# A change to a kernel

A Trainium2 kernel in Tile. Each change is traced through the code before it is run; then its result is given, and at the end why.

## The inputs

From the reference program:

~~~python
D_MODEL = 1024
BATCH = 1
SEQ = 512
DEPTH = 1
GLA_HEADS = 4
GLA_DK = 64
GLA_DV = 128
GLA_LOWRANK = 16
GLA_TAU = 16.0
GLA_CHUNK = 64
MOBA_HEADS = 8
MOBA_DH = 64
MOBA_BLOCK = 256
MOBA_TOPK = 3
MOBA_QCHUNK = 128
REL_BUCKETS = 32
REL_MAX_DIST = 128
MEM_LEN = 256
MEM_HEADS = 4
MEM_DH = 128
N_GROUPS = 4
EXPERTS_PER_GROUP = 8
N_EXPERTS = N_GROUPS * EXPERTS_PER_GROUP
TOPK_IN_GROUP = 2
D_EXPERT = 512
MOE_BLOCK = 128
EPS = 1e-6
GLA_QK = GLA_HEADS * GLA_DK
GLA_V = GLA_HEADS * GLA_DV
MOBA_W = MOBA_HEADS * MOBA_DH
MEM_W = MEM_HEADS * MEM_DH
IN_SPLITS = (GLA_QK, GLA_QK, GLA_V, GLA_V, GLA_LOWRANK, MOBA_W, MOBA_W, MOBA_W, D_MODEL, D_MODEL)
D_IN = sum(IN_SPLITS)
SPLIT_POINTS = tuple(sum(IN_SPLITS[:i + 1]) for i in range(len(IN_SPLITS) - 1))
kernel_name = 'hybrid_gla_moba_hmoe_block'
_drawn_inputs = setup_inputs
def setup_inputs(seed: int = 0) -> dict:
    key = jax.random.key(seed)
    ks = jax.random.split(key, 26)
    f32 = jnp.float32
    L = DEPTH
    def nrm(k, shape, scale):
        return jax.random.normal(k, shape, f32) * scale
    def gain(k, shape):
        return 1.0 + 0.02 * jax.random.normal(k, shape, f32)
    return {
        'x': nrm(ks[0], (BATCH, SEQ, D_MODEL), 1.0),
        'mem': nrm(ks[1], (BATCH, MEM_LEN, D_MODEL), 1.0),
        'g_mem': gain(ks[2], (D_MODEL,)),
        'rel_bias': nrm(ks[3], (REL_BUCKETS, MOBA_HEADS), 0.5),
        'g_mix': gain(ks[4], (L, D_MODEL)),
        'w_in': nrm(ks[5], (L, D_MODEL, D_IN), D_MODEL ** -0.5),
        'w_alpha_up': nrm(ks[6], (L, GLA_LOWRANK, GLA_QK), GLA_LOWRANK ** -0.5),
        'b_alpha': nrm(ks[7], (L, GLA_QK), 0.1),
        'g_gla_head': gain(ks[8], (L, GLA_HEADS, GLA_DV)),
        'w_proj_gla': nrm(ks[9], (L, GLA_V, D_MODEL), GLA_V ** -0.5),
        'w_proj_moba': nrm(ks[10], (L, MOBA_W, D_MODEL), MOBA_W ** -0.5),
        'w_out': nrm(ks[11], (L, D_MODEL, D_MODEL), D_MODEL ** -0.5),
        'g_cross': gain(ks[12], (L, D_MODEL)),
        'w_cq': nrm(ks[13], (L, D_MODEL, MEM_W), D_MODEL ** -0.5),
        'w_ckv': nrm(ks[14], (L, D_MODEL, 2 * MEM_W), D_MODEL ** -0.5),
        'w_co': nrm(ks[15], (L, MEM_W, D_MODEL), MEM_W ** -0.5),
        'g_moe': gain(ks[16], (L, D_MODEL)),
        'w_router_group': nrm(ks[17], (L, D_MODEL, N_GROUPS), D_MODEL ** -0.5),
        'b_router_group': nrm(ks[18], (L, N_GROUPS), 0.01),
        'w_router_expert': nrm(ks[19], (L, D_MODEL, N_EXPERTS), D_MODEL ** -0.5),
        'b_router_expert': nrm(ks[20], (L, N_EXPERTS), 0.01),
        'w_exp_gate': nrm(ks[21], (L, N_EXPERTS, D_MODEL, D_EXPERT), D_MODEL ** -0.5),
        'w_exp_up': nrm(ks[22], (L, N_EXPERTS, D_MODEL, D_EXPERT), D_MODEL ** -0.5),
        'w_exp_down': nrm(ks[23], (L, N_EXPERTS, D_EXPERT, D_MODEL), D_EXPERT ** -0.5),
        'g_final': gain(ks[24], (D_MODEL,)),
    }
def setup_inputs(seed=0):
    import zlib
    import numpy as np
    out = dict(_drawn_inputs(seed))
    spreads = {}
    factors = {'g_mem': 6.391,
     'g_gla_head': 3.826,
     'g_cross': 8.0,
     'b_router_group': 22.688,
     'b_router_expert': 26.8,
     'g_final': 8.145,
     'g_moe': 8.0}
    for name, (base, spread) in spreads.items():
        noise = np.random.default_rng([zlib.crc32(name.encode()), seed]).standard_normal(out[name].shape)
        drawn = base * np.exp(spread * noise) if base else spread * noise
        out[name] = __import__('jax').numpy.asarray(drawn.astype(out[name].dtype))
    for name, factor in factors.items():
        out[name] = (out[name] * factor).astype(out[name].dtype)
    return out
~~~

## The kernel

This version passes the check below. Parts that the changes do not touch are left out, as marked.

~~~python
import math
from contextlib import ExitStack
from itertools import islice
import numpy as np
import concourse.bass as bass
import concourse.tile as tile
from concourse import mybir
from concourse._compat import with_exitstack
F32 = mybir.dt.float32
F32R = mybir.dt.float32r
BF16 = mybir.dt.bfloat16
I16 = mybir.dt.int16
I32 = mybir.dt.int32
U8 = mybir.dt.uint8
U32 = mybir.dt.uint32
AF = mybir.ActivationFunctionType
ALU = mybir.AluOpType
AX = mybir.AxisListType
P = 128
T = 512
NT = T // P
D = 1024
KD = D // P
NE = 32
CAP = 64
ESTR = 512
NX = (2 * T) // CAP
MASKED = -1.0e30
LOWEST = -3.0e38
EPS = 1e-6
def _t5_buckets():
    n = np.arange(256)
    nf = np.maximum(n, 1).astype(np.float32)
    large = 16 + (np.log(nf / np.float32(16)) / np.float32(math.log(8.0)) * np.float32(16)).astype(np.int32)
    large = np.minimum(large, 31)
    return np.where(n < 16, n, large)
def _shape_constants():
# ... lines 38 to 42 left out
    row = np.concatenate([jcode, e512, np.arange(NE, dtype=np.float32), np.arange(NX, dtype=np.float32)])
    keep = np.concatenate(
        [np.eye(P, dtype=np.float32), np.tile(row, (P, 1)), (ESTR * (p // CAP) + p % CAP).astype(np.float32)[:, None]], axis=1
# ... lines 46 to 53 left out
C_KEEP, C_EARLY = _shape_constants()
def bcast_rows(ap, n):
    return bass.AP(tensor=ap.tensor, offset=ap.offset, ap=[[0, P], [1, n]])
@with_exitstack
def block_kernel(ctx, tc, x, mem, g_mem, rel_bias, g_mix, w_in, w_alpha_up, b_alpha, g_gla_head, w_proj_gla,
# ... lines 59 to 62 left out
    V, S, G, PE, SY = nc.vector, nc.scalar, nc.gpsimd, nc.tensor, nc.sync
# ... lines 64 to 67 left out
    cp = ctx.enter_context(tc.tile_pool(name="cp", bufs=1))
    bp = ctx.enter_context(tc.tile_pool(name="bp", bufs=NB))
    mp = ctx.enter_context(tc.tile_pool(name="mp", bufs=MB))
    sp = ctx.enter_context(tc.tile_pool(name="sp", bufs=4))
    pp = ctx.enter_context(tc.tile_pool(name="pp", bufs=8, space=bass.MemoryType.PSUM))
    dp = ctx.enter_context(tc.tile_pool(name="dp", bufs=1, space=bass.MemoryType.DRAM))
    ctx.enter_context(tc.manual_schedule(engines=MANUAL))
    def blk(name, shape, dt=F32):
        return bp.tile([P] + list(shape), dt, tag="b", name=name)
    def med(name, shape, dt=F32, parts=P):
        return mp.tile([parts] + list(shape), dt, tag="m", name=name)
    def small(name, shape, dt=F32):
        few = math.prod(shape) <= 8
        return sp.tile([P] + list(shape), dt, tag="few" if few else f"s_{name}", name=name, bufs=NS if few else 1)
    def ps(name, shape, parts=P):
        return pp.tile([parts] + list(shape), F32, tag="p", name=name)
    def cut(b):
        at = [0]
        def take(shape, dt=F32):
            size = math.prod(shape) * mybir.dt.size(dt) // 4
            o, at[0] = at[0], at[0] + size
            ap = b[:, o:at[0]]
            if dt != F32:
                ap = ap.bitcast(dt)
            return ap.rearrange("p (a b) -> p a b", b=shape[-1]) if len(shape) > 1 else ap
        return take
    def rows2(name, n, w=T, dt=F32):
        per = 1024 // w
        b = [blk(f"{name}{i}", [per, w], dt) for i in range(-(-n // per))]
        return [b[k // per][:, k % per, :] for k in range(n)]
    def hilo(name, n=KD, w=T):
        return rows2(name + "h", n, w, F32R), rows2(name + "l", n, w, F32R)
    def f(ap):
        return ap.bitcast(F32)
    def mm3(o, lh, ll, rh, rl, first, last):
        PE.matmul(o, lh, rh, start=first, stop=False)
        PE.matmul(o, lh, rl, start=False, stop=False)
        PE.matmul(o, ll, rh, start=False, stop=last)
    def mm(o, l, r, first=True, last=True, **kw):
        PE.matmul(o, l, r, start=first, stop=last, **kw)
    def tcol(t):
        return slice(t * P, (t + 1) * P)
    marks = set()
    def weave(main, fill):
        for req in main:
            if isinstance(req, str):
                while req not in marks:
                    next(fill)
            else:
                while req > 0:
                    step = next(fill, None)
                    if step is None:
                        break
                    req -= step
    def drain(*gens):
        for g in gens:
            for _ in g:
                pass
    def steps(g, n):
        for _ in range(n):
            next(g, None)
    plan, loaded, ready, used = [], [], [], [0]
    def wview(w):
        return w.rearrange("(k p) n -> p k n", p=P)
    def add_feat(w, c0, nt):
        for i in range(nt):
            plan.append((wview(w)[:, :, c0 + i * P:c0 + (i + 1) * P], KD, P))
    def add_rows(w, c0, n, kparts=(4, 4)):
        kk = 0
        for kn in kparts:
            plan.append((wview(w)[:, kk:kk + kn, c0:c0 + n], kn, n))
            kk += kn
# ... lines 140 to 160 left out
    def split(hi, lo, src, eng=V):
        S.activation(hi, src, AF.Copy)
        eng.tensor_tensor(lo, src, f(hi), op=ALU.subtract)
    def wload(n):
        while len(loaded) < min(n, len(plan)):
            src, k, w = plan[len(loaded)]
            raw = blk("wraw", [k, w])
            SY.dma_start(raw, src)
            loaded.append(raw)
    def wsplit(n, eng=V):
        wload(n)
        while len(ready) < min(n, len(plan)):
            _, k, w = plan[len(ready)]
            hi, lo = blk("whi", [k, w], F32R), blk("wlo", [k, w], F32R)
            split(hi, lo, loaded[len(ready)], eng)
            ready.append((hi, lo))
    def wnext(k, n):
        i = used[0]
        assert plan[i][1:] == (k, n), (i, plan[i][1:], k, n)
        used[0] += 1
        wload(i + 1 + AHEAD)
        wsplit(i + 1 + SAHEAD)
        return ready[i]
    keep = cp.tile([P, C_KEEP.shape[1]], F32, name="keep")
    x_in = [blk(f"xi{t}", [D]) for t in range(NT)]
    g_row = bp.tile([1, D], F32, tag="b", name="g_row")
# ... lines 187 to 196 left out
    ident = keep[:, 0:128]
# ... lines 198 to 211 left out
    neghalf = cp.tile([P, 4], F32, name="neghalf")
    ones_c = cp.tile([P, 1], BF16, name="ones_c")
# ... lines 214 to 220 left out
    gmask = first([4, P], U8)
    def keep_warm(n):
        o = ps("warm", [P])
        for _ in range(n):
            mm(o, ones_b, ones_b)
# ... lines 226 to 246 left out
    def norm_rows(rows, gain):
        return scaled_rows(rows, rms_scale(rows), gain)
    def scaled_rows(rows, r, gain):
        xr = blk("xr", [D])
        V.scalar_tensor_tensor(xr, rows, r, gain, op0=ALU.mult, op1=ALU.mult)
        return xr
    class Feat:
        def __init__(self, name, n=KD, w=T):
            self.per = 1024 // w
            self.hb = [blk(f"{name}h{i}", [self.per, w], F32R) for i in range(n // self.per)]
            self.lb = [blk(f"{name}l{i}", [self.per, w], F32R) for i in range(n // self.per)]
            self.hi = [self.hb[k // self.per][:, k % self.per, :] for k in range(n)]
            self.lo = [self.lb[k // self.per][:, k % self.per, :] for k in range(n)]
        def put(self, k0, cols, src):
            parts = [((k0 + j) // self.per, src[:, j:j + self.per, :]) for j in range(0, src.shape[1], self.per)]
            for b, part in parts:
                S.activation(self.hb[b][:, :, cols], part, AF.Copy)
            for b, part in parts:
                V.tensor_tensor(self.lb[b][:, :, cols], part, f(self.hb[b][:, :, cols]), op=ALU.subtract)
    def to_feat(xr, dst, t, between=lambda: None):
        for h in range(2):
            if h:
                between()
            t_ps = ps("tps", [4, P])
            for j in range(4):
                PE.transpose(t_ps[:, j, :], xr[:, (4 * h + j) * P:(4 * h + j + 1) * P], ident)
            dst.put(4 * h, tcol(t), t_ps)
    def feat(o, wh, wl, xh, xl, us=0.65):
        nk = len(xh)
        for k in range(nk):
            mm3(o, wh[:, k, :], wl[:, k, :], xh[k], xl[k], k == 0, k == nk - 1)
            yield us
    def in_feat(n, evac, src, mark=None, w=T):
        for i in range(n):
            wh, wl = wnext(KD, P)
            o = ps("fo", [w])
            yield from feat(o, wh, wl, src.hi, src.lo, 0.65 * w / T)
            evac(i, o)
        marks.add(mark)
# ... lines 286 to 300 left out
    rg, vg, qk = rows2("rg", NT), rows2("vg", NT), rows2("qk", 4)
# ... lines 302 to 305 left out
    V.tensor_tensor_reduce(out=junk[:, 1], in0=x_in[0][:, 512:], in1=x_in[0][:, 512:], scale=1.0 / D, scalar=EPS,
                           op0=ALU.mult, op1=ALU.add, accum_out=ssq[:, 1:2])
# ... lines 308 to 319 left out
    def between():
        r1.append(rms_scale(x_in[1]))
        wsplit(2)
# ... lines 323 to 360 left out
    tbd = dp.tile([8, P, 384], F32, name="tbd")
    tbias = []
    def load_bias():
        SY.dma_start(tbd, tb.rearrange("h (a u) -> h a u", a=1).to_broadcast([8, P, 384]))
        tbias.extend(rows2("tbias", 8, 256))
        tap = tbd[:, :, :]
        for h in range(8):
            SY.dma_start(tbias[h], bass.AP(tensor=tap.tensor, offset=tap.offset + 127 + P * 384 * h,
                                           ap=[[383, P], [1, 256]]))
# ... lines 370 to 388 left out
    def queries(i, o):
        rows = rows2(f"qm{i}", 2, dt=F32R)
        for a, own in enumerate(halves):
            S.activation(rows[a][own], o[own], AF.Copy, scale=0.125)
        for a, own in enumerate(halves):
            V.scalar_tensor_tensor(rows[a][halves[1 - a]], o[own], 0.125, f(rows[a][own]), op0=ALU.mult,
                                   op1=ALU.subtract)
            qmT.append(rows[a])
    def project():
        yield from in_feat(2, lambda i, o: S.activation(qk[2 + i], o, AF.Copy), hT)
        yield from in_feat(2, lambda i, o: S.activation(qk[i], o, AF.Copy, scale=0.125), hT, mark="qk")
        yield from in_rows(lambda t, o: S.activation(vg[t], o, AF.Copy), hT, mark="v")
        yield from in_feat(4, keys, hT)
        yield from in_feat(4, queries, hT)
        vm.extend(rows2("vm", NT))
        yield from in_rows(lambda t, o: S.activation(vm[t], o, AF.Copy), hT)
    gla_out = []
    def gla():
        at_ps = ps("at_ps", [T], parts=16)
        for t in range(NT):
            PE.transpose(at_ps[:, tcol(t)], alr[:, t, :], ident)
        alrT = med("alrT", [T], parts=17)
        G.memset(alrT, 1.0)
        V.tensor_copy(alrT[0:16, :], at_ps)
        ghb = med("ghb", [512])
        SY.dma_start(ghb, bcast_rows(g_gla_head, 512))
        yield 2.0
        loga = blk("loga", [NT, 256])
        zz, ab = [], []
        for i in range(2):
            z_ps = ps("z_ps", [2, 256])
            for j in range(2):
                mm(z_ps[:, j, :], alrT[:, tcol(2 * i + j)], wup)
            zz.append(z_ps.rearrange("p a b -> p (a b)"))
            ab.append(med("tmp", [512]))
            S.activation(ab[i], zz[i], AF.Abs)
        for i in range(2):
            S.activation(ab[i], ab[i], AF.Exp, scale=-1.0)
        for i in range(2):
            S.activation(ab[i], ab[i], AF.Ln, bias=1.0)
            V.scalar_tensor_tensor(loga[:, 2 * i:2 * i + 2, :].rearrange("p a b -> p (a b)"), zz[i], 0.0, ab[i],
                                   op0=ALU.min, op1=ALU.subtract)
        att = [blk(f"att{i}", [2, NT, P]) for i in range(2)]
        for i in range(2):
            G.memset(att[i], 0.0)
        yield "qk"
        q3, k4s, decs, st = [None] * 2, [None] * 2, [None] * 2, [None] * 2
        def c3(ap):
            return ap.rearrange("p (c t) -> p c t", t=64)
        for hp in range(2):
            b_ps = ps("b_ps", [T])
            for t in range(NT):
                mm(b_ps[:, tcol(t)], loga[:, t, tcol(hp)], tri)
            b_sb, dm, q1, k2 = rows2(f"gw{hp}", 4)
            q3[hp] = med("q3", [512])
            k4s[hp] = k4 = med("k4", [512])
            S.activation(b_sb, b_ps, AF.Copy, scale=1.0 / 16.0)
            bv = c3(b_sb)
            V.tensor_tensor(c3(dm), bv, bv[:, :, 31:32].to_broadcast([P, 8, 64]), op=ALU.subtract)
            S.activation(q1, dm, AF.Exp)
            S.activation(k2, dm, AF.Exp, scale=-1.0)
            V.tensor_tensor(q1, qk[hp], q1, op=ALU.mult)
            V.tensor_tensor(k2, qk[2 + hp], k2, op=ALU.mult)
            V.tensor_tensor(c3(dm), bv[:, :, 63:64].to_broadcast([P, 8, 64]), bv, op=ALU.subtract)
            S.activation(k4, dm, AF.Exp)
            V.tensor_tensor(k4, qk[2 + hp], k4, op=ALU.mult)
            decs[hp] = dec = small("dec", [8])
            S.activation(dec, bv[:, :, 63], AF.Exp)
            S.activation(q3[hp], b_sb, AF.Exp)
            V.tensor_tensor(q3[hp], qk[hp], q3[hp], op=ALU.mult)
            yield 6.0
            for half in range(2):
                sl = slice(64 * half, 64 * half + 64)
                a_ps = ps("a_ps", [NT, P])
                for t in range(NT):
                    mm(a_ps[:, t, :], k2[sl, tcol(t)], q1[sl, tcol(t)])
                V.copy_predicated(att[hp][:, half], gmask, a_ps)
            yield 1.0
            kr_ps = ps("kr_ps", [NT, P])
            for t in range(NT):
                PE.transpose(kr_ps[:, t, :], k4[:, tcol(t)], ident)
            kr = med("kr", [NT, P])
            V.tensor_copy(kr, kr_ps)
            yield GF[hp]
            yield "v"
            st[hp] = blk(f"st{hp}", [8, P])
            kv_ps = [ps(f"kv{i}", [4, P]) for i in range(2)]
            for c in range(7):
                rs = slice(64 * (c % 2), 64 * (c % 2) + 64)
                for half in range(2):
                    h = 2 * hp + half
                    mm(kv_ps[c % 2][64 * half:64 * half + 64, c // 2, :], kr[rs, c // 2, 64 * half:64 * half + 64],
                       vg[c // 2][rs, tcol(h)], skip_group_check=True)
            for c in range(7):
                kv = kv_ps[c % 2][:, c // 2, :]
                if c == 0:
                    V.tensor_copy(st[hp][:, 1, :], kv)
                else:
                    V.scalar_tensor_tensor(st[hp][:, c + 1, :], st[hp][:, c, :], dec[:, c:c + 1], kv, op0=ALU.mult,
                                           op1=ALU.add)
            yield 2.0
        for t in range(NT):
            G.tensor_tensor(rg[t], rg[t], ghb, op=ALU.mult)
        def finish(t, ot):
            t_ps = ps("ogt", [4, P])
            for h in range(4):
                PE.transpose(t_ps[:, h, :], ot[:, h, :], ident)
            og.put(0, tcol(t), t_ps)
        og = Feat("og", 4)
        gla_out.append(og)
        prev = None
        for t in range(NT):
            o_ps = [ps(f"o_ps{half}", [2, P]) for half in range(2)]
            sq = med("tmp", [4, P])
            for half in range(2):
                sl = slice(64 * half, 64 * half + 64)
                for hp in range(2):
                    h = 2 * hp + half
                    o = o_ps[half][:, hp, :]
                    mm(o, att[hp][:, half, t, :], vg[t][:, tcol(h)], True, False, skip_group_check=True)
                    for c in (2 * t, 2 * t + 1):
                        if c:
                            rs = slice(64 * (c % 2), 64 * (c % 2) + 64)
                            mm(o[rs], q3[hp][sl, c * 64:(c + 1) * 64], st[hp][sl, c, :], False, c == 2 * t + 1,
                               skip_group_check=True)
                S.activation(sq[:, half:4:2, :], o_ps[half], AF.Square)
            ss = small("ss4", [4])
            V.tensor_reduce(ss, sq, axis=AX.X, op=ALU.add)
            V.tensor_scalar(ss, ss, 1.0 / 128, EPS, op0=ALU.mult, op1=ALU.add)
            rr = small("rr4", [4])
            G.tensor_tensor(rr, ss, neghalf, op=ALU.pow)
            ot = med("ot", [4, P])
            for h in range(4):
                V.scalar_tensor_tensor(ot[:, h, :], o_ps[h % 2][:, h // 2, :], rr[:, h:h + 1], rg[t][:, tcol(h)],
                                       op0=ALU.mult, op1=ALU.mult)
            yield 2.5
            if prev:
                finish(*prev)
            prev = (t, ot)
        yield 2.0
        finish(*prev)
    fill = project()
    weave(gla(), fill)
# ... lines 532 to 536 left out
    def gates():
        for z in (zg, zm):
            z.extend(rows2("z", 8))
            yield from in_feat(8, lambda i, o: S.activation(z[i], o, AF.Copy), hT)
    def moba():
        def scores(hp, i):
            L = (i + 1) * P
            far = max(i - 1, 0) * P
            res = []
            for half in range(2):
                h = 2 * hp + half
                s_ps = ps("s_ps", [max(L, 256)])
                for part in range(2):
                    mm(s_ps, qmT[h][:, tcol(i)], kmT[h][part][:, 0:max(L, 256)], part == 0, part == 1)
                s_ps = s_ps[:, 0:L]
                pr = med("pr", [512])
                mx = small("mx", [2])
                if far:
                    V.tensor_reduce(mx[:, 1:2], s_ps[:, 0:far], axis=AX.X, op=ALU.max)
                V.tensor_tensor_reduce(out=pr[:, far:L], in0=s_ps[:, far:L],
                                       in1=tbias[h] if i else tbias[h][:, 128:256], scale=1.0,
                                       scalar=mx[:, 1:2] if far else MASKED, op0=ALU.add, op1=ALU.max,
                                       accum_out=mx[:, 0:1])
                nm = small("nm", [1])
# ... lines 561 to 567 left out
        def normalise(i, res):
            for pr, sm in res:
                if i > 1:
                    V.tensor_tensor(sm[:, 0:1], sm[:, 0:1], sm[:, 1:2], op=ALU.add)
                ri = small("ri", [1])
                V.reciprocal(ri, sm[:, 0:1])
                V.tensor_scalar(pr[:, 0:(i + 1) * P], pr[:, 0:(i + 1) * P], ri, None, op0=ALU.mult)
        def transposed(i, res, pts):
            for (pr, _), (pa, pb) in zip(res, pts):
                t_ps = ps("ptp", [i + 1, P])
                for j in range(i + 1):
                    PE.transpose(t_ps[:, j, :], pr[:, tcol(j)], ident)
                n = min(i + 1, 2)
                S.activation(pa[:, 0:n, tcol(i)], t_ps[:, 0:n, :], AF.Copy)
                if i > 1:
                    S.activation(pb[:, 0:i - 1, tcol(i - 2)], t_ps[:, 2:i + 1, :], AF.Copy)
        def values(hp, pts):
            o_ps = ps("mo_ps", [T])
            for j in range(NT):
                for half in range(2):
                    h = 2 * hp + half
                    sl = slice(64 * half, 64 * half + 64)
                    pa, pb = pts[half]
                    p_j = pa[:, j, j * P:] if j < 2 else pb[:, j - 2, (j - 2) * P:]
                    mm(o_ps[sl, j * P:], vm[j][:, h * 64:(h + 1) * 64], p_j, j == 0, j == NT - 1, skip_group_check=True)
            split(om.hi[hp], om.lo[hp], o_ps)
        items = [(hp, i) for hp in range(4) for i in range(NT)]
        prev = None
        for hp, i in items:
# ... lines 597 to 644 left out
    def out_half(c):
        wos = [wnext(2, 512) for q in range(4)]
        def part(o, t, ks):
            for k in ks:
                mm3(o, mT.hi[k][:, tcol(t)], mT.lo[k][:, tcol(t)], wos[k // 2][0][:, k % 2, :],
                    wos[k // 2][1][:, k % 2, :], k == 0, k == KD - 1)
        early = 2 if c == 0 else 0
        o = [ps("xo", [512]) for t in range(early)]
        for t in range(early):
            part(o[t], t, range(KD - 1))
        for t in range(NT):
            if t < early:
                part(o[t], t, [KD - 1])
            else:
                o.append(ps("xo", [512]))
                part(o[t], t, range(KD))
# ... lines 661 to 674 left out
    for _ in range(16):
# ... lines 676 to 679 left out
    def queries(h, o):
        split(qc[0][h], qc[1][h], o)
        if h == 1:
            S.activation(small("warm", [1]), neghalf[:, 0:1], AF.Exp)
        wsplit(used[0] + QW[h])
    drain(in_feat(4, queries, hc))
    wr = route([KD, 40])
    G.memset(wr[:, :, 4:8], 0.0)
    SY.dma_start(wr[:, :, 0:4], w_router_group[0].rearrange("(k p) n -> p k n", p=P))
    SY.dma_start(wr[:, :, 8:40], w_router_expert[0].rearrange("(k p) n -> p k n", p=P))
    rbias = route([40])
    G.memset(rbias[:, 4:8], LOWEST)
    SY.dma_start(rbias[:, 0:4], bcast_rows(b_router_group, 4))
    SY.dma_start(rbias[:, 8:40], bcast_rows(b_router_expert, 32))
    gmo = med("gmo", [P])[0:8, :]
    SY.dma_start(gmo, g_moe[0].rearrange("(k p) -> k p", p=P))
    gps = ps("gps", [8])
    PE.transpose(gps, gmo, ident[0:8, 0:8])
    gcol = cp.tile([P, KD], F32, name="gcol")
    V.tensor_copy(gcol, gps)
    gmo2 = med("gmo2", [256])[0:4, :]
    SY.dma_start(gmo2, g_moe[0].rearrange("(q p) -> q p", p=256))
    gps2 = ps("gps2", [2, 4])
    for j in range(2):
        PE.transpose(gps2[:, j, :], gmo2[:, j:256:2], ident[0:4, 0:4])
    gfeat = cp.tile([P, KD], F32, name="gfeat")
    V.tensor_copy(gfeat.rearrange("p (q j) -> p j q", j=2), gps2)
    V.tensor_tensor(wr, wr, gcol.rearrange("p (k a) -> p k a", a=1).to_broadcast([P, KD, 40]), op=ALU.mult)
    SC = 1.0 / math.sqrt(128.0)
    vc = blk("vc", [2, 512])
    xrh = [blk(f"xrh{t}", [D], F32R) for t in range(NT)]
    xrl = [blk(f"xrl{t}", [D], F32R) for t in range(NT)]
    lg = route([NT, 40])
    pr_c, pt_c, oc, wco, r2, hx, sc_c, ssq, x2o = {}, {}, {}, [], {}, {}, {}, {}, {}
    def c_scores(t):
        sc_c[t] = [ps("cs_ps", [2, 256]) for hh in range(2)]
        for h in range(4):
            mm3(sc_c[t][h // 2][:, h % 2, :], qc[0][h][:, tcol(t)], qc[1][h][:, tcol(t)], kc[0][:, h, :], kc[1][:, h, :],
                True, True)
    def c_exp(t):
        pr_c[t] = []
        for s_ps in sc_c.pop(t):
            nm = small("nm2", [2])
            V.tensor_reduce(nm, s_ps, axis=AX.X, op=ALU.max)
            V.tensor_scalar(nm, nm, -SC, None, op0=ALU.mult)
            pr = med("prc", [2, 256])
            sm = small("sm2", [2])
            for a in range(2):
                S.activation(pr[:, a, :], s_ps[:, a, :], AF.Exp, bias=nm[:, a:a + 1], scale=SC,
                             accum_out=sm[:, a:a + 1])
            pr_c[t].append((pr, sm))
    def c_normalise(t):
        for pr, sm in pr_c[t]:
            ri = small("ri2", [2])
            V.reciprocal(ri, sm)
            for a in range(2):
                V.tensor_scalar(pr[:, a, :], pr[:, a, :], ri[:, a:a + 1], None, op0=ALU.mult)
    def c_transpose(t):
        pt_c[t] = ptc = blk("ptc", [4, 2, P])
        for hh, (pr, _) in enumerate(pr_c.pop(t)):
            t_ps = ps("ptc_ps", [4, P])
            for a in range(2):
                for j in range(2):
                    PE.transpose(t_ps[:, 2 * a + j, :], pr[:, a, tcol(j)], ident)
            S.activation(ptc[:, 2 * hh:2 * hh + 2].rearrange("p a j q -> p (a j) q"), t_ps, AF.Copy)
    def c_values(t):
        ptc = pt_c.pop(t)
        o_ps = ps("co_ps", [4, P])
        for h in range(4):
            for j in range(2):
                mm(o_ps[:, h, :], vc[:, j, tcol(h)], ptc[:, h, j, :], j == 0, j == 1)
        oc[t] = med("och", [4, P], F32R), med("ocl", [4, P], F32R)
        split(*oc[t], o_ps)
    def c_out(t, c):
        if c == 0:
            hx[t] = blk("hx", [KD, P])
            ssq[t] = small("ss2", [2])
        och, ocl = oc[t]
        o = ps("x2o", [512])
        for k in range(4):
            w = wco[2 * c + k // 2]
            mm(o, och[:, k, :], w[0][:, k % 2, :], k == 0, False)
            mm(o, och[:, k, :], w[1][:, k % 2, :], False, False)
        for k in range(4):
            mm(o, ocl[:, k, :], wco[2 * c + k // 2][0][:, k % 2, :], False, k == 3)
        x2o[t, c] = o
    def c_residual(t, c):
        xs = x_sb[t][:, 512 * c:512 * c + 512]
        V.tensor_tensor(xs, x2o.pop((t, c)), xs, op=ALU.add)
        junk = med("sqj", [512])
        S.activation(junk, xs, AF.Square, scale=1.0 / math.sqrt(D), accum_out=ssq[t][:, c:c + 1])
    def c_feat(t, h):
        t_ps = ps("hx_ps", [4, P])
        for j in range(4):
            PE.transpose(t_ps[:, j, :], x_sb[t][:, (4 * h + j) * P:(4 * h + j + 1) * P], ident)
        S.activation(hx[t][:, 4 * h:4 * h + 4, :], t_ps, AF.Copy)
    def c_logits(t):
        l_ps = ps("l_ps", [40])
        for k in range(KD):
            mm(l_ps, hx[t][:, k, :], wr[:, k, :], k == 0, k == KD - 1)
        V.scalar_tensor_tensor(lg[:, t, :], l_ps, r2[t], rbias, op0=ALU.mult, op1=ALU.add)
    def c_scale(t):
        ms = small("ms", [1])
        V.scalar_tensor_tensor(ms, ssq[t][:, 0:1], EPS, ssq[t][:, 1:2], op0=ALU.add, op1=ALU.add)
        r2[t] = small("rr", [1])
        G.tensor_tensor(r2[t], ms, neghalf[:, 0:1], op=ALU.pow)
    def paired(x):
        return x.rearrange("a (q p j) -> a q j p", p=P, j=2)
    def c_high(t):
        S.activation(xrh[t].rearrange("a (q j p) -> a q j p", p=P, j=2), paired(x_sb[t]), AF.Copy, scale=r2[t])
    def c_low(t):
        for q in range(KD // 2):
            h = slice(2 * q * P, 2 * (q + 1) * P)
            lo, hi = (x[t][:, h].rearrange("a (j p) -> a j p", j=2) for x in (xrl, xrh))
            V.scalar_tensor_tensor(lo, x_sb[t][:, h].rearrange("a (p j) -> a j p", j=2), r2[t], f(hi), op0=ALU.mult,
                                   op1=ALU.subtract)
    def load_gate_up(e, to=None):
        for i, (q, w) in enumerate((q, w) for q in range(4) for w in (w_exp_gate, w_exp_up)):
            b = to[i % len(to)] if to else blk("we", [2, 512])
            SY.dma_start(b, wexp(w, e, 2 * q, 2 * q + 2))
            yield b
    def load_down(e, to=None):
        for q in range(4):
            b = to[q % len(to)].rearrange("p k n -> p (k n)") if to else blk("we", [D])
            SY.dma_start(b.rearrange("p (k n) -> p k n", k=1), wexp(w_exp_down, e, q, q + 1))
            yield b
    def load_down_halves(e):
        for c in range(2):
            for q in range(2):
                b = blk("we", [2, 512])
                rows = w_exp_down[0][e][2 * q * P:(2 * q + 2) * P, 512 * c:512 * c + 512]
                SY.dma_start(b, rows.rearrange("(k p) n -> p k n", p=P))
                yield b
    blocks = [[] for _ in range(NE)]
    eloads, elimit = [0], [SPILL[2]]
    def load_pairs():
        for p in range(NE // 2):
            pair = 2 * p, 2 * p + 1
            for loads, n in ((load_gate_up, 2), (load_down_halves if p == NE // 2 - 1 else load_down, 1)):
                each = [loads(e) for e in pair]
                for q in range(4):
                    for e, load in zip(pair, each):
                        for b in islice(load, n):
                            blocks[e].append(b)
                            yield
    pair_loads = load_pairs()
    def eload(n):
        while eloads[0] < min(n, elimit[0]):
            next(pair_loads)
            eloads[0] += 1
    def wexp(w, e, k0, k1):
        rows = w[0][e] if isinstance(e, int) else w[0][e].rearrange("a k n -> (a k) n")
        return rows[k0 * P:k1 * P, :].rearrange("(p k) n -> p k n", p=P)
    def rt(name, shape, dt=F32):
        return cp.tile([P] + list(shape), dt, name="rt_" + name)
    def bc(ap, shape):
        return ap.to_broadcast([P] + shape)
# ... lines 837 to 839 left out
    OH = [route([NT, NE]) for i in range(2)]
    OHb = rt("OHb", [NT, NE], BF16)
    code = rt("code", [NT, 2])
    def first_max(i, vals, t):
        V.max(top[i][:, t, :], vals)
        at = small("at", [8], U32)
        V.max_index(at, top[i][:, t, :], vals)
        pos = small("pos", [1])
        V.tensor_copy(pos, at[:, 0:1])
        return pos
    def c_route(t):
        g = first_max(0, lg[:, t, 0:8], t)
        pen = small("pen", [4, 1])
        V.tensor_scalar(pen[:, :, 0], e32[:, 0:4], g, MASKED, op0=ALU.not_equal, op1=ALU.mult)
        el = small("el", [NE])
        V.tensor_tensor(el.rearrange("p (g j) -> p g j", g=4), lg[:, t, 8:40].rearrange("p (g j) -> p g j", g=4),
                        bc(pen, [4, 8]), op=ALU.add)
        V.tensor_scalar(OH[0][:, t, :], e32, first_max(1, el, t), None, op0=ALU.is_equal)
        el2 = small("el2", [NE])
        V.scalar_tensor_tensor(el2, OH[0][:, t, :], MASKED, el, op0=ALU.mult, op1=ALU.add)
        V.tensor_scalar(OH[1][:, t, :], e32, first_max(2, el2, t), None, op0=ALU.is_equal)
        V.tensor_tensor(OHb[:, t, :], OH[0][:, t, :], OH[1][:, t, :], op=ALU.add)
    def c_code(t):
        rk_ps = ps("rk_ps", [NE])
        mm(rk_ps, ones_b, e4, True, False)
        for s in range(t):
            mm(rk_ps, ones_b, OHb[:, s, :], False, False)
        mm(rk_ps, upper, OHb[:, t, :], False, True)
        for i in range(2):
            junk = small("rkj", [NE])
            V.tensor_tensor_reduce(out=junk, in0=rk_ps, in1=OH[i][:, t, :], scale=1.0, scalar=0.0, op0=ALU.mult,
                                   op1=ALU.add, accum_out=code[:, t, i:i + 1])
    def tile_hots(oh, rel, t, ns, a=None):
        a = med("oha", [ns]) if a is None else a
        V.tensor_scalar(a, jc[:, 0:ns], rel[:, t, 0:1], None, op0=ALU.is_equal)
        V.scalar_tensor_tensor(oh[:, t, :], jc[:, 0:ns], rel[:, t, 1:2], a, op0=ALU.is_equal, op1=ALU.add)
    def c_gather_part(t, kk, q):
        for a in range(2):
            mm(g0[kk][:, a, :], (xrh, xrl)[q][t][:, tcol(2 * kk + a)], oh[:, t, :], t == 0 and a == 0 and q == 0,
               t == NT - 1 and q == 1, skip_group_check=True)
    def c_gather(t, kks=range(KD // 2)):
        for kk in kks:
            if t == 0:
                g0[kk] = ps("g_ps", [2, 4 * CAP])
            for q in range(2):
                if not (t == NT - 1 and q == 0):
                    c_gather_part(t, kk, q)
            if t == NT - 1:
                k = 2 * kk
                S.activation(xT[k], g0[kk][:, 0, :], AF.Copy, scale=gfeat[:, k:k + 1])
                V.tensor_scalar(xT[k + 1], g0[kk][:, 1, :], gfeat[:, k + 1:k + 2], None, op0=ALU.mult)
    ge, gs, ex, den = (route([NT, n]) for n in (4, 1, 1, 1))
# ... lines 892 to 894 left out
    def c_weights():
        V.tensor_tensor(ge, gl, bc(gm, [NT, 4]), op=ALU.subtract)
        V.tensor_tensor(ex, m2, m1, op=ALU.subtract)
        S.activation(ge, ge, AF.Exp)
        S.activation(ex, ex, AF.Exp)
        V.tensor_reduce(gs, ge, axis=AX.X, op=ALU.add)
        V.scalar_tensor_tensor(den, ex, 1.0, gs, op0=ALU.add, op1=ALU.mult)
        V.reciprocal(wts[:, :, 0:1], den)
        V.tensor_tensor(wts[:, :, 1:2], wts[:, :, 0:1], ex, op=ALU.mult)
        V.tensor_scalar(sid, e512, pslot, None, op0=ALU.add)
    def c_bcast():
        cw.extend((med("codes", [2, T], I16), blk("wts", [2, T])))
        for q, src in enumerate((code, wts)):
            for i in range(2):
                b_ps = ps("cb_ps", [T])
                for t in range(NT):
                    PE.transpose(b_ps[:, tcol(t)], bc(src[:, t, i:i + 1], [P]), ident)
                S.activation(cw[q][:, i, :], b_ps, AF.Copy)
                yield
    g0, oh = {}, blk("oh", [NT, 4 * CAP], F32R)
    xT = rows2("xT", KD, 4 * CAP)
    vgen = in_rows(lambda t, o: S.activation(vc[:, t, :], o, AF.Copy), mn, nt=2)
    c_scores(0)
    c_exp(0)
    c_scores(1)
    c_exp(1)
    steps(vgen, 8)
    c_normalise(0)
    c_normalise(1)
    drain(vgen)
    wco.extend(wnext(2, 512) for _ in range(2))
    eload(PRE[0])
    c_transpose(0)
    c_scores(2)
    c_transpose(1)
    c_values(0)
    wco.extend(wnext(2, 512) for _ in range(2))
    c_scores(3)
    c_exp(2)
    for t in range(NT):
        c_out(t, 0)
        if t:
            c_route(t - 1)
        else:
            c_normalise(2)
        c_residual(t, 0)
        c_out(t, 1)
        c_residual(t, 1)
        if t + 1 < NT:
            c_values(t + 1)
        else:
            eload(PRE[2])
            c_gather(0, [2, 3])
        if t:
            c_low(t - 1)
        c_scale(t)
        if t:
            c_code(t - 1)
            tile_hots(oh, code, t - 1, 4 * CAP)
        if t == NT - 1:
            c_gather(1, LATE[0])
        c_feat(t, 0)
        if t == NT - 1:
            c_gather(1, LATE[1])
        c_feat(t, 1)
        c_high(t)
        if t == 0:
            c_exp(3)
            c_normalise(3)
        if t + 2 < NT:
            c_transpose(t + 2)
        if t == 1:
            eload(PRE[1])
        if t == 2:
            c_gather(0, [0, 1])
        c_logits(t)
    c_route(NT - 1)
    c_gather(1, LATE[2])
    c_gather(2)
    c_code(NT - 1)
    tile_hots(oh, code, NT - 1, 4 * CAP)
    c_low(NT - 1)
    for kk in range(KD // 2):
        c_gather_part(NT - 1, kk, 0)
    bcast = c_bcast()
    steps(bcast, 2)
    c_weights()
    c_gather(NT - 1)
    S.activation(small("warm", [1]), neghalf[:, 0:1], AF.Silu)
    spilled = []
    def spill_list():
        ct_ps = ps("ct_ps", [NE])
        for t in range(NT):
            mm(ct_ps, ones_b, OHb[:, t, :], t == 0, t == NT - 1)
        extra = rt("extra", [NE])
        V.tensor_scalar(extra, ct_ps, float(CAP), None, op0=ALU.is_gt)
# ... lines 991 to 1000 left out
        yield
        le = med("le", [NX, NE])
        cum_b = bc(cum.rearrange("p (a n) -> p a n", a=1), [NX, NE])
        V.tensor_tensor(le, cum_b, bc(ix.rearrange("p (x a) -> p x a", a=1), [NX, NE]), op=ALU.is_le)
        xe = rt("xe", [NX])
        V.tensor_reduce(xe, le, axis=AX.X, op=ALU.add)
        yield
        V.tensor_tensor(le, cum_b, le, op=ALU.mult)
        xb = rt("xb", [NX])
        V.tensor_reduce(xb, le, axis=AX.X, op=ALU.max)
        yield
        V.tensor_tensor(xb, ix, xb, op=ALU.subtract)
        V.tensor_scalar(xb, xb, 1.0, float(CAP), op0=ALU.add, op1=ALU.mult)
        V.scalar_tensor_tensor(xb, xe, float(ESTR), xb, op0=ALU.mult, op1=ALU.add)
# ... lines 1015 to 1018 left out
    def group_hots(g):
        rel = small("rel", [NT, 2])
        V.tensor_scalar(rel, code, -float(4 * ESTR * g), None, op0=ALU.add)
        oh = blk("oh", [NT, 4 * CAP], F32R)
        for t in range(NT):
            tile_hots(oh, rel, t, 4 * CAP)
        return oh
    def gather(oh, xT, ns, to=None):
        for k in range(KD):
            if len(xT) == k:
                xT.extend(rows2("xT", 4, ns))
            o = to[k % 2] if to else ps("g_ps", [ns])
            for t in range(NT):
                for q, src in enumerate((xrh, xrl)):
                    mm(o, src[t][:, tcol(k)], oh[:, t, :], t == 0 and q == 0, t == NT - 1 and q == 1)
            S.activation(xT[k], o, AF.Copy, scale=gfeat[:, k:k + 1])
            yield
    def slot_rows(codes, n=P, oa=None):
        ot, oa = med("ot", [T], F32R)[0:n], (med("oa", [T]) if oa is None else oa)[0:n]
        c0, c1 = (cw[0][0:n, i, :] for i in range(2))
        V.tensor_scalar(oa, c0, codes, None, op0=ALU.is_equal)
        V.scalar_tensor_tensor(ot, c1, codes, oa, op0=ALU.is_equal, op1=ALU.add)
        ws = small("ws", [2])[0:n]
        for i, c in enumerate((c0, c1)):
            V.scalar_tensor_tensor(oa, c, codes, cw[1][0:n, i, :], op0=ALU.is_equal, op1=ALU.mult,
                                   accum_out=ws[:, i:i + 1])
        V.tensor_tensor(ws[:, 0:1], ws[:, 0:1], ws[:, 1:2], op=ALU.add)
        return ot, ws
    def gate_up(gu, k, xk, ws):
        for q in range(2):
            for x, w, own in zip(xk, ws, halves):
                mm(gu[q][own], x, w[2 * (k // 2) + q][:, k % 2, :], k == 0, k == KD - 1, skip_group_check=True)
    def hidden(gu, ws, n=P, hid=None):
        hid = (med("hid", [4, P]) if hid is None else hid)[0:n]
        row = hid.rearrange("p a b -> p (a b)")
        S.activation(row, gu[0][0:n], AF.Silu)
        V.scalar_tensor_tensor(row, row, ws[:, 0:1], gu[1][0:n], op0=ALU.mult, op1=ALU.mult)
        return hid
    def hidden_t(hid, n=P, t_ps=None):
        t_ps = ps("ht_ps", [4, n]) if t_ps is None else t_ps
        for a in range(4):
            PE.transpose(t_ps[:, a, :], hid[:, a, :], ident[0:n, 0:n])
        hid_t = med("hid_t", [4, n])
        S.activation(hid_t, t_ps, AF.Copy)
        return hid_t
    def down(y_ps, hid_t, ft, ws, cs=(0, 1)):
        for c in cs:
            for i, (w, own) in enumerate(zip(ws, halves)):
                mm(y_ps[c][own], hid_t[:, ft, 64 * i:64 * i + 64], w[8 + ft][:, 512 * c:512 * c + 512], ft == 0,
                   ft == 3, skip_group_check=True)
    def rows_hilo(y, n=P, parts=None):
        parts = [a[0:n] for a in parts or (med("yh", [512], F32R), med("yl", [512], F32R))]
        split(*parts, y[0:n])
        return parts
    def product(o, ot, t, y, first=True):
        for i in range(2):
            mm(o, ot[:, tcol(t)], y[i], first and i == 0, i == 1)
    def combine(ot, ys, to=None):
        for t in range(NT):
            for c, y in ys.items():
                o = to[t] if to else ps("c_ps", [512])
                product(o, ot, t, y)
                xs = x_sb[t][:, 512 * c:512 * c + 512]
                V.tensor_tensor(xs, o, xs, op=ALU.add)
                yield t, c
# ... lines 1084 to 1114 left out
    NP = NE // 2
# ... lines 1116 to 1176 left out
    def x_part(i, t):
        a, n = ranges[i]
        return x_sb[t][:, a:a + n]
    def y_part(i):
        return y_ps[i][:, 0:ranges[i][1]]
    def last_down(i, fts):
        a, n = ranges[i]
        c, a = divmod(a, 512)
        for ft in fts:
            for e, (b, own) in enumerate(zip(w, halves)):
                mm(y_ps[i][own, 0:n], hid_t[:, ft, 64 * e:64 * e + 64], b[8 + 2 * c + ft // 2][:, ft % 2, a:a + n],
                   ft == 0, ft == 3, skip_group_check=True)
    y = [[med(q, [n], F32R) for q in ("yh", "yl")] for _, n in ranges]
    def high(i):
        S.activation(y[i][0], y_part(i), AF.Copy)
    def low(i):
        V.tensor_tensor(y[i][1], y_part(i), f(y[i][0]), op=ALU.subtract)
    def products(i):
        n = ranges[i][1]
        o = [ps("c_ps", [512 // n, n]) for _ in range(NT * n // 512)]
        o = [b[:, q, :] for b in o for q in range(512 // n)]
        for t in range(NT):
            product(o[t], ot, t, y[i])
        return o
    def add(o, i, t):
        V.tensor_tensor(x_part(i, t), o[t], x_part(i, t), op=ALU.add)
    def square(i, t):
        S.activation(blk("sqj", [512])[:, 0:ranges[i][1]], x_part(i, t), AF.Square, scale=1.0 / math.sqrt(D),
                     accum_out=ssq[t][:, i:i + 1])
    def gains(t):
        G.tensor_tensor(xo[t][:, 0:512], x_part(0, t), gf[:, 0:512], op=ALU.mult)
    def scale(t):
        ms = small("ms", [1])
        V.tensor_reduce(ms, ssq[t], axis=AX.X, op=ALU.add)
        G.tensor_tensor(r[t], ms, neghalf[:, 0:1], op=ALU.pow)
    def low_half(t):
        S.activation(xo[t][:, 0:512], xo[t][:, 0:512], AF.Copy, scale=r[t])
    def high_half(t):
        V.scalar_tensor_tensor(xo[t][:, 512:], x_sb[t][:, 512:], r[t], gf[:, 512:], op0=ALU.mult, op1=ALU.mult)
# ... lines 1216 to 1238 left out
        add(o2, 2, t)
        square(2, t)
        if t >= 2:
            scale(t - 2)
    for t in range(NT):
        if t == 0:
            scale(2)
        low_half(t)
        high_half(t)
        if t == 0:
            scale(3)
        if t + 1 < NT:
            SY.dma_start(out[tcol(t), :], xo[t])
    S.dma_start(out[tcol(t), 0:512], xo[t][:, 0:512])
    SY.dma_start(out[tcol(t), 512:], xo[t][:, 512:])
WIDE = 2, 2, 2, 2
SPILL = 15, 2, 376
MEM_AT, WOS = (0, 1), {5: 4, 6: 4}
LATE = [], [], range(4)
BC_AT = 2
GF = (2.0, 8.0)
KDUP = "SV"
QW = (0, 3, 4, 4)
NB = 48
WARM = (14, 12)
DEPTH = 35, 33
OH_AT = 3
AHEAD, SAHEAD = 4, 2
FILL = (4, 3), (5, 3), (5, 4), (5, 4)
MANUAL = None
PRE = (8, 16, 16)
MB = 13
NS = 24
_INS = ['x', 'mem', 'g_mem', 'rel_bias', 'g_mix', 'w_in', 'w_alpha_up', 'b_alpha', 'g_gla_head', 'w_proj_gla',
        'w_proj_moba', 'w_out', 'g_cross', 'w_cq', 'w_ckv', 'w_co', 'g_moe', 'w_router_group', 'b_router_group',
        'w_router_expert', 'b_router_expert', 'w_exp_gate', 'w_exp_up', 'w_exp_down', 'g_final']
_OUTS = [((1, 512, 1024), 'float32')]
def kernel(**inputs):
    import concourse.bacc as _bacc
    import concourse.tile as _tile
    from concourse.bass_utils import run_bass_kernel_spmd as _run
    nc = _bacc.Bacc("TRN2", target_bir_lowering=False, num_devices=1, dynamic_dma_scratch_size=1024)
    arrays, args = {}, []
    named = [(name, np.ascontiguousarray(inputs[name])) for name in _INS]
    for name, a in named + [("c_keep", C_KEEP), ("c_early", C_EARLY)]:
        arrays[f"in_{name}_dram"] = a
        args.append(nc.dram_tensor(f"in_{name}_dram", a.shape, mybir.dt.from_np(a.dtype), kind="ExternalInput").ap())
    for i, (shape, dtype) in enumerate(_OUTS):
        dt = mybir.dt.from_np(np.dtype(dtype))
        args.append(nc.dram_tensor(f"out_{i}_dram", shape, dt, kind="ExternalOutput").ap())
# ... lines 1289 to 1293 left out
~~~

## The check

Each version is built for the chip and then run in the instruction-level simulator with its race detector on. The run must end, and the outputs must be finite and agree with the reference within bounds. A version can fail by a data race, a semaphore race, a deadlock, NaN or inf, wrong values, a read of memory that it has not written, or a refusal by the build. The simulator fills memory that was never written with NaN and refuses most reads of bytes that still belong to an earlier tile. Tile gives a tile its slot at its first write; tiles of one tag take their slots in the order in which the code first writes them, while other ready work may be reordered; a deadlock over slots is found when the kernel is built. The race detector takes semaphore waits and drains, with what follows from them, as order. Queue order serves between TensorE's matmuls and transposes, except in the row-tile case below; on another engine it does not order a compute instruction's write after an earlier compute instruction's read, whatever the distance. It also counts as data races, when nothing orders them, two engines on one PSUM bank and 32-partition quadrant, reads included; two matmuls from different row tiles of one tiling mode into one bank and quadrant; and two Pool instructions in which different Q7 cores both read or both write the same 16 partitions, the cores being counted from each operand's start partition. A wait on an engine's compute instruction covers its earlier compute instructions. Most reads of SBUF or PSUM bytes last written under another tensor's name are refused, padding included.

## Change 1, to the kernel above

~~~diff
--- before.py
+++ after.py
@@ -457,12 +457,13 @@
             S.activation(q3[hp], b_sb, AF.Exp)
             V.tensor_tensor(q3[hp], qk[hp], q3[hp], op=ALU.mult)
             yield 6.0
+            a_ps = [ps("a_ps", [NT, P]) for half in range(2)]
+            for t in range(NT):
+                for half in range(2):
+                    sl = slice(64 * half, 64 * half + 64)
+                    mm(a_ps[half][:, t, :], k2[sl, tcol(t)], q1[sl, tcol(t)])
             for half in range(2):
-                sl = slice(64 * half, 64 * half + 64)
-                a_ps = ps("a_ps", [NT, P])
-                for t in range(NT):
-                    mm(a_ps[:, t, :], k2[sl, tcol(t)], q1[sl, tcol(t)])
-                V.copy_predicated(att[hp][:, half], gmask, a_ps)
+                V.copy_predicated(att[hp][:, half], gmask, a_ps[half])
             yield 1.0
             kr_ps = ps("kr_ps", [NT, P])
             for t in range(NT):
@@ -500,17 +501,19 @@
         for t in range(NT):
             o_ps = [ps(f"o_ps{half}", [2, P]) for half in range(2)]
             sq = med("tmp", [4, P])
+            for hp in range(2):
+                for half in range(2):
+                    mm(o_ps[half][:, hp, :], att[hp][:, half, t, :], vg[t][:, tcol(2 * hp + half)], hp == 0, False,
+                       skip_group_check=True)
+            for hp in range(2):
+                for i in range(2):
+                    for half in range(2):
+                        c = 2 * t + (i + half) % 2
+                        sl, rs = (slice(64 * a, 64 * a + 64) for a in (half, c % 2))
+                        if c:
+                            mm(o_ps[half][rs, hp, :], q3[hp][sl, c * 64:(c + 1) * 64], st[hp][sl, c, :], False, True,
+                               skip_group_check=True)
             for half in range(2):
-                sl = slice(64 * half, 64 * half + 64)
-                for hp in range(2):
-                    h = 2 * hp + half
-                    o = o_ps[half][:, hp, :]
-                    mm(o, att[hp][:, half, t, :], vg[t][:, tcol(h)], True, False, skip_group_check=True)
-                    for c in (2 * t, 2 * t + 1):
-                        if c:
-                            rs = slice(64 * (c % 2), 64 * (c % 2) + 64)
-                            mm(o[rs], q3[hp][sl, c * 64:(c + 1) * 64], st[hp][sl, c, :], False, c == 2 * t + 1,
-                               skip_group_check=True)
                 S.activation(sq[:, half:4:2, :], o_ps[half], AF.Square)
             ss = small("ss4", [4])
             V.tensor_reduce(ss, sq, axis=AX.X, op=ALU.add)
@@ -774,9 +777,17 @@
             PE.transpose(t_ps[:, j, :], x_sb[t][:, (4 * h + j) * P:(4 * h + j + 1) * P], ident)
         S.activation(hx[t][:, 4 * h:4 * h + 4, :], t_ps, AF.Copy)
     def c_logits(t):
-        l_ps = ps("l_ps", [40])
+        lt_ps, l_ps = ps("lt_ps", [P]), ps("l_ps", [40])
         for k in range(KD):
-            mm(l_ps, hx[t][:, k, :], wr[:, k, :], k == 0, k == KD - 1)
+            mm(lt_ps[64 * (k % 2):64 * (k % 2) + 40], wr[:, k, :], hx[t][:, k, :], k < 2, k >= KD - 2,
+               skip_group_check=True)
+        lt = med("lt", [P])
+        for i in range(2):
+            rs = slice(64 * i, 64 * i + 40)
+            (S.activation(lt[rs], lt_ps[rs], AF.Copy) if i else V.tensor_copy(lt[rs], lt_ps[rs]))
+        for i in range(2):
+            rs = slice(64 * i, 64 * i + 40)
+            mm(l_ps, lt[rs], ident[rs, rs], i == 0, i == 1)
         V.scalar_tensor_tensor(lg[:, t, :], l_ps, r2[t], rbias, op0=ALU.mult, op1=ALU.add)
     def c_scale(t):
         ms = small("ms", [1])
~~~

### Trace

1. Hunks.
- Hunk 1 (`gla`, scores): both `a_ps` tiles (tag "p", [128,4,128] fp32) are allocated together. The matmuls alternate `half` inside `t`. Both `copy_predicated` follow all eight matmuls.
- Hunk 2 (`gla`, output): in `o_ps[half]` ([128,2,128]) the `att` matmuls come first with `start = hp == 0`. The `q3`/`st` matmuls follow with start False and stop True, chunk `c = 2t + (i+half)%2`. The `Square` activations move after them.
- Hunk 3 (`c_logits`): new PSUM tile `lt_ps` [128,128] and new SBUF tile `lt` (tag "m"). The operands `wr`/`hx` are swapped, with outputs on partitions 0–39 and 64–103. Two copies follow, one on VectorE and one on ScalarE, then two matmuls against `ident[rs, rs]` into `l_ps` [128,40].

2. Hunk 1, banks. Each `a_ps` holds 4×128×4 = 2048 bytes per partition, one bank. `half=0` reads `k2[0:64]`, `q1[0:64]`, the row tile at row 0, and writes `a_ps[0]`. `half=1` reads partitions 64–127, the row tile at row 64, and writes `a_ps[1]`. Do two row tiles meet in one bank? Issue runs (t0,h0), (t0,h1), … (t3,h1), and each row tile keeps to its own tile. Both tiles are live together, and two live tiles do not share a bank. `a_ps = [ps("a_ps", [NT, P]) for half in range(2)]` closes it.

3. Hunk 1, values. Each matmul has `first=True, last=True` and writes its own columns `t*128…`. A start clears bits, not data, so column block 0 survives the starts for t=1..3, and nothing accumulates. `copy_predicated` reads all four blocks after they are written.

4. Hunk 1, slots. Two tag "p" tiles are live here instead of one, out of `bufs=8`. No `yield` falls between the allocation and the copies, so `fill` adds nothing inside the block. `b_ps` was read by `S.activation(b_sb, b_ps, …)` earlier. An `in_feat` filler holds one "fo" tile. The tiles `in_rows` holds are left out, so no total is formed.

5. Hunk 2, written-bits. `o_ps[half]` uses 1024 bytes of one bank. For hp=0 the `att` matmul (K=128, M=128, all four quadrants) starts. It clears the bank's bits and sets columns 0–127. For hp=1, with start False, columns 128–255 have clear bits, so it overwrites and sets them. The Trainium skill, "PSUM — Partial Sum Buffer", names this idiom: start only on the first matmul into the bank, with later groups on disjoint columns. Would a start on hp=1 have wiped hp=0's bits before the `q3` matmuls? It would, and `hp == 0` is the line that avoids it.

6. Hunk 2, chunks by hand.
- t=0: (i0,h0) c=0 is skipped by `if c`. (i0,h1) c=1, (i1,h0) c=1, and (i1,h1) c=0 is skipped. Each half gets c=1 on partitions 64–127. `st[:,0,:]`, never written, is not read.
- t=1: h0 gets c=2 then 3, h1 gets c=3 then 2.
- t=3: h0 gets 6 then 7, h1 gets 7 then 6. `st[:,7,:]` is written by the c=6 trip of `range(7)`.

Each chunk lands on `rs = 64*(c%2)`, as before, and adds once onto set bits. Every one carries stop, which has no effect on the bits. The sums equal the old ones.

7. Hunk 2, row tiles. `q3[hp][sl]` and `st[hp][sl]` have `sl` taken from `half`, and the output is `o_ps[half]`. So the row-0 tile writes only `o_ps[0]` and the row-64 tile only `o_ps[1]`. The `att` matmuls use the full array, another tiling mode, where queue order serves. The `Square` reads are ScalarE reads of tiles TensorE wrote, and Tile gives them waits. This hunk holds.

8. Hunk 3, first matmuls. `wr[:, k, :]` is [128,40] stationary, and `hx[t][:, k, :]` is [128,128] moving, both fp32 in SBUF. The output is 40 partitions × 128 columns.
- k=0: partitions 0–39, start, clears quadrants 0–1.
- k=1: partitions 64–103, start, clears quadrants 2–3.
- k=2,4,6 add on 0–39 and k=3,5,7 add on 64–103, with stop at 6 and 7.

The two groups sit in different quadrants, so neither start clears the other's bits. All eight use K=128 from partition 0, one row position with two column positions. `skip_group_check=True` is given.

9. Hunk 3, copies. VectorE reads `lt_ps[0:40]` (quadrants 0–1) and ScalarE reads `lt_ps[64:104]` (quadrants 2–3). Are two engines on one bank and quadrant? The quadrants differ, so no. Both ranges were written in step 8. `lt` is written on 0–39 and 64–103, and only those ranges are read afterwards. Start partitions 0 and 64 are legal for input and output.

10. Hunk 3, values. `ident[0:40,0:40]` and `ident[64:104,64:104]` are each a 40×40 identity from `np.eye` in `keep`. `lt[rs].T @ I` gives [128 tokens, 40]. The sum of the even-k and odd-k parts is the old logit. `l_ps` is fully written before `scalar_tensor_tensor` reads it.

11. Hunk 3, the last two matmuls: `mm(l_ps, lt[rs], ident[rs, rs], i == 0, i == 1)`.
- i=0: operands on partitions 0–39, K=40, row position 0.
- i=1: operands on partitions 64–103, K=40, row position 64.

Both have M=128, so both write all four quadrants of the one `l_ps` bank, columns 0–39. The shapes are identical, so the tiling mode is the same. These are two row tiles of one mode into one bank and quadrant. The Trainium skill, "PSUM — Partial Sum Buffer", says different row tiles may not access one bank at once and that software has to synchronise them. It reports a collision error for such writes at four or more columns.

12. Does a wait order them? The i=0 matmul waits on VectorE's copy into `lt[0:40]`. The i=1 matmul waits on ScalarE's copy into `lt[64:104]`. That copy depends on the `lt_ps` matmuls (k=7 at the latest), which precede the i=0 matmul in the queue. Suppose ScalarE's copy is also serialised behind VectorE's copy on the same bank: that still covers only the k loop. Nothing ScalarE does depends on the i=0 matmul. Between these two TensorE instructions Tile gives queue order only, and the check does not accept queue order across row tiles of one tiling mode in one bank and quadrant. The two lines are issued back to back with no drain. The pair is unordered at the first call, `c_logits(0)`, and at t=1..3.

13. Hunk 3, slots. `c_logits` now takes two "p" tiles and one "m" tile. At t=2 the live tiles include `g0[0]` and `g0[1]` from `c_gather(0, [0, 1])`. At t=3 all four `g0` are held, and `x2o` has been popped by `c_residual`. That is 4 + `lt_ps` + `l_ps` = 6 of 8. At t=0, `sc_c[3]` has been consumed by `c_exp(3)`. For tag "m" at t=0, the long holders are `oc[1]` (2 tiles) and `pr_c[3]` (2), plus `lt`, against MB = 13. Any holders in left-out lines are not counted. The printed lines show no slot cycle.

14. Weighing. Hunks 1 and 2 keep each row tile in its own PSUM tile and keep their sums. Hunk 3 is right in value but puts row tiles 0 and 64 into `l_ps` with only queue order between them, on every schedule. A build refusal or a slot deadlock would come earlier, but no printed line shows one. The forecast is a data race on the `l_ps` bank at the second identity matmul of `c_logits(0)`.

Verdict before the run: it fails with a data race (chance of passing: 8 in 100).

### Result

The version failed with a data race.

~~~text
PsumBankConflict: PSUM bank conflict (core 0): PE WRITE(l_ps_4180) and the earlier PE WRITE(l_ps_4180) both use PSUM bank 3, partitions 0-31, and nothing orders them: the earlier instruction is PE instruction #2251 and engine PE is only synchronized with PE instructions through #2250. PSUM collision: two Tensor Engine matmuls from different row tiles (stationary operands at SBUF partitions 0 and 64, tiling mode 64x128) write the same PSUM bank quadrant (partitions 0-127 and 0-127) without ordering. The PE array runs different row tiles of one tiling mode concurrently; on trn2 this is NRT error 1004 (PSUM_COLLISION) at 4 or more fp32 columns per matmul and silently wrong sums at 1-2 columns.
Prior Instruction I-4192 :  PE Matmult wait:S[DVE_49]>=491 out=[dt.float32@l_ps_4180_set:[[40, 128], [1, 40]]] in=[dt.float32@keep_74_set:[[337, 40], [1, 40]], dt.float32@lt_4189_set:[[128, 40], [1, 128]]] start_tensor_calc=True stop_tensor_calc=False tile_size=(64, 128) tile_position=(0, 0)  update:S[PE_49]++1
Current Instruction I-4193 :  PE Matmult wait:S[Activation_49]>=381 out=[dt.float32@l_ps_4180_set:[[40, 128], [1, 40]]] in=[dt.float32@keep_74_set+21632:[[337, 40], [1, 40]], dt.float32@lt_4189_set+8192:[[128, 40], [1, 128]]] start_tensor_calc=False stop_tensor_calc=True tile_size=(64, 128) tile_position=(64, 0)  update:S[PE_49]++1
~~~

## Trying a fix

Steps 11 and 12 found it: instructions I-4192 and I-4193 are the two identity matmuls into `l_ps`, at tile positions (0, 0) and (64, 0), with PE synchronised only through #2250. Both need one row tile, so both copies must land on partitions 0–39.

~~~diff
--- before.py
+++ after.py
@@ -782,11 +782,10 @@
             mm(lt_ps[64 * (k % 2):64 * (k % 2) + 40], wr[:, k, :], hx[t][:, k, :], k < 2, k >= KD - 2,
                skip_group_check=True)
-        lt = med("lt", [P])
+        lt = med("lt", [2, P])
         for i in range(2):
             rs = slice(64 * i, 64 * i + 40)
-            (S.activation(lt[rs], lt_ps[rs], AF.Copy) if i else V.tensor_copy(lt[rs], lt_ps[rs]))
+            (V.tensor_copy(lt[0:40, i, :], lt_ps[rs]) if i else S.activation(lt[0:40, i, :], lt_ps[rs], AF.Copy))
         for i in range(2):
-            rs = slice(64 * i, 64 * i + 40)
-            mm(l_ps, lt[rs], ident[rs, rs], i == 0, i == 1)
+            mm(l_ps, lt[0:40, i, :], ident[0:40, 0:40], i == 0, i == 1)
         V.scalar_tensor_tensor(lg[:, t, :], l_ps, r2[t], rbias, op0=ALU.mult, op1=ALU.add)
     def c_scale(t):
~~~

Both identity matmuls now contract partitions 0–39 at row position 0, so queue order serves between them. `lt` takes 1024 bytes per partition, within the 2048 of other tag "m" tiles, and the tile count stays. VectorE moves partitions 64–103 to 0–39, as `queries` already moves halves. The risk left is a later fault that the stop hid, or router logits whose changed summation order flips a choice of expert; both look small. Chance of passing: 86 in 100.

The patched version passed the check.

The run confirms that both identity matmuls at row position 0 pass on queue order; nothing ran on a chip. The patch cures the fault and gives up only the overlap of the two row tiles. "both copies must land on partitions 0–39" is too strong: both on 64–103, with `ident[64:104, 64:104]`, would also share a row tile. "Both need one row tile" is too strong as well: two row tiles may stay if each has its own PSUM tile and the two parts are added afterwards, or if a wait orders the second matmul after the first. Hunks 1 and 2 ran only together with hunk 3, so neither is proven alone.

## Why change 1 failed

Row tiles of one tiling mode may not write one PSUM bank and quadrant together, and software must order them; the message and the Trainium skill, "PSUM — Partial Sum Buffer", agree. Both give error 1004 from 4 columns, so with 40 a chip would be harmed when the pair overlaps (not run). Before the change, `mm(l_ps, hx[t][:, k, :], wr[:, k, :], ...)` contracted all 128 partitions, so `l_ps` met no second row tile.

The trace in hindsight. Steps 11 and 12 decided it, and both hold. Steps 4 and 13 left slot totals open because `in_rows` and other holders are left out; the version was built and reached the simulator, so there was no refusal and no slot deadlock. The patched version leaves the `gla` hunks and the k loop into `lt_ps` unchanged and passes, which agrees with steps 2–8 as far as the check goes. The trace named no second fault, and none showed in the patched version.

To carry over. When matmuls whose operands start at different partitions (here 0 and 64) write one PSUM bank, check whether they are different row tiles of one tiling mode in the same quadrant; if so, something beyond queue order must order them. Waits on the producers of their operands do not do so, unless the producer that the second matmul waits for is itself ordered after the first matmul by a wait.
